# A change to a kernel

A Trainium2 kernel in Tile. Each change is traced through the code before it is run; then its result is given, and at the end why.

## The inputs

From the reference program:

~~~python
D_MODEL = 1024
BATCH = 1
SEQ = 256
DEPTH = 2
CTX_LEN = 256
GRID_W = 64
EPS = 1e-6
BR_WIDTH = D_MODEL // 2
N_BRANCH = 3
DA_SUB = 64
DA_VDIM = 2 * DA_SUB
DA_HEADS = BR_WIDTH // DA_VDIM
DA_QK = DA_HEADS * 2 * DA_SUB
BLOCK_Q = 128
ROPE_BASE = 10000.0
ROPE_NF = DA_SUB // 4
HY_WIDTH = BR_WIDTH
HY_SHORT = 3
HY_BANDS = 16
HY_EMB = 1 + 2 * HY_BANDS
HY_HIDDEN = 64
HY_TARGET = 1e-2
HY_FAST_DECAY = 0.3
HY_SLOW_DECAY = 1.5
HY_MIN_DECAY = math.log(HY_TARGET) / HY_SLOW_DECAY
HY_MAX_DECAY = math.log(HY_TARGET) / HY_FAST_DECAY
GM_WIDTH = BR_WIDTH
GM_GROUPS = 8
GM_CHUNK = 128
COL_K = 0
COL_V = COL_K + DA_QK
COL_Q = COL_V + BR_WIDTH
COL_GA = COL_Q + DA_QK
COL_HY = COL_GA + BR_WIDTH
COL_GB = COL_HY + 3 * HY_WIDTH
COL_GM = COL_GB + BR_WIDTH
COL_GC = COL_GM + 2 * GM_WIDTH
COL_MG = COL_GC + BR_WIDTH
COL_END = COL_MG + N_BRANCH * D_MODEL
N_HEADS = 16
HEAD_DIM = 64
ATTN_DIM = N_HEADS * HEAD_DIM
ROT_DIM = HEAD_DIM // 4
ROPE_THETA = 500000.0
D_FF = 2816
def setup_inputs(seed=0):
    out = dict(first_inputs(seed))
    for name, value in second_inputs(seed + 1).items():
        if name != "x":
            out[name + "_2"] = value
    return out
def setup_inputs(seed=0):
    import zlib
    import numpy as np
    out = dict(_drawn_inputs(seed))
    spreads = {}
    factors = {'da_lambda': 5.81,
     'da_subln': 4.72,
     'hy_short_b': 3.471,
     'gm_ln_g': 8.0,
     'gm_ln_b': 8.0,
     'gm_bs': 2.708,
     'ffn1_norm_2': 5.003,
     'mix_norm_2': 7.568,
     'ffn2_norm_2': 5.536,
     'kv_norm_2': 8.0,
     'final_norm_2': 2.722}
    for name, (base, spread) in spreads.items():
        noise = np.random.default_rng([zlib.crc32(name.encode()), seed]).standard_normal(out[name].shape)
        drawn = base * np.exp(spread * noise) if base else spread * noise
        out[name] = __import__('jax').numpy.asarray(drawn.astype(out[name].dtype))
    for name, factor in factors.items():
        out[name] = (out[name] * factor).astype(out[name].dtype)
    return out
~~~

## The kernel

This version passes the check below. Parts that the changes do not touch are left out, as marked.

~~~python
import math
from contextlib import ExitStack, nullcontext
import numpy as np
import concourse.bass as bass
import concourse.tile as tile
from concourse import mybir
from concourse.masks import make_identity
from concourse._compat import with_exitstack
F32 = mybir.dt.float32
F32R = mybir.dt.float32r
BF16 = mybir.dt.bfloat16
AF = mybir.ActivationFunctionType
OP = mybir.AluOpType
AX = mybir.AxisListType
EPS = 1e-6
CK, CV, CQ, CGA, CHY, CGB, CGM, CGC, CMG = 0, 512, 1024, 1536, 2048, 3584, 4096, 5120, 5632
DFF = 2816
GAP = 2600.0
GAP2 = 1000.0
LAM_INIT = [0.8 - 0.6 * math.exp(-0.3 * l) for l in range(2)]
def r32(ap):
    return ap.bitcast(F32)
@with_exitstack
def model(ctx: ExitStack, tc: tile.TileContext, I, COL, out, dump=None):
    nc = tc.nc
    PE, ACT, DVE, POOL, SP = nc.tensor, nc.scalar, nc.vector, nc.gpsimd, nc.sync
    dump = dump or (lambda name, ap: None)
    keep = ctx.enter_context(tc.tile_pool(name="keep", bufs=1))
    wp = ctx.enter_context(tc.tile_pool(name="weights", bufs=1))
    psA = ctx.enter_context(tc.tile_pool(name="psA", bufs=4, space=bass.MemoryType.PSUM))
    psB = ctx.enter_context(tc.tile_pool(name="psB", bufs=1, space=bass.MemoryType.PSUM))
    def bank(shape=(128, 512), tag="aux"):
        return psB.tile(list(shape), F32, name=tag, tag=tag, bufs=2 if tag == "aux" else 1)
    def mbank():
        return psA.tile([128, 512], F32, name="mm", tag="mm")
    bg, owed = [], [0.0]
    def step():
        try:
            owed[0] += next(bg[0])
        except StopIteration:
            bg.pop(0)
    def tick(ns):
        owed[0] = max(owed[0] - ns, 0.0) if bg else 0.0
        if bg and owed[0] == 0.0:
            step()
    def drain():
        while bg:
            step()
        owed[0] = 0.0
    ident = keep.tile([128, 128], F32, name="ident")
    make_identity(nc, ident)
    cols = keep.tile([128, I["cols"].shape[1]], F32, name="cols")
    SP.dma_start(cols, I["cols"])
    def col(name, l=None, n=None):
        o, w = COL[name if l is None else f"{name}{l}"]
        return cols[:, o:o + w] if n is None else cols[:, o + n:o + n + 1]
    mhalf = keep.tile([128, 8], F32, name="mhalf")
    POOL.memset(mhalf, -0.5)
    def xtile(shape=(128, 2, 1024), dt=F32):
        return keep.tile(list(shape), dt, name="xs", tag="xs")
    pool = ctx.enter_context(tc.tile_pool(name="work", bufs=1))
    def w2(shape=(128, 512)):
        return pool.tile(list(shape), F32, name="w2", tag="w2", bufs=4)
    def pm(shape=(128, 512)):
        return pool.tile(list(shape), F32, name="pm", tag="pm", bufs=3)
    def sqd(shape=(128, 256)):
        return pool.tile(list(shape), F32, name="sqd", tag="sqd", bufs=2)
    def small(w=1, tag="small"):
        return pool.tile([128, w], F32, name=tag, tag=tag, bufs=8)
    def slot(tag, shape, dt=F32):
        return pool.tile(shape, dt, name=tag, tag=tag, bufs=1)
    def st(shape, dt=F32R):
        return pool.tile(shape, dt, name="st", tag="st", bufs=4)
    last_split = [None, None]
    def split(hi, lo, src):
        last_split[:] = ACT.activation(hi, src, AF.Copy), DVE.tensor_tensor(lo, src, r32(hi), op=OP.subtract)
    rawalloc, hlalloc, early = [], [], []
    def rawload(W, k0, kbn, c0, n):
        raw = rawalloc.pop(0) if rawalloc else wp.tile([128, 4, 512], F32, name="raw", tag="raw", bufs=2)
        SP.dma_start(raw[:, :kbn, :n],
                     W[k0 * 128:(k0 + kbn) * 128, c0:c0 + n].rearrange("(k p) n -> p k n", p=128))
        return raw
    def wload(W, k0, kbn, c0, n):
        raw = rawload(W, k0, kbn, c0, n)
        got = []
        for s in range(0, kbn, 2):
# ... lines 87 to 89 left out
            else:
                hi = wp.tile([128, 2, 512], F32R, name="hi", tag="hi", bufs=4)
                lo = wp.tile([128, 2, 512], F32R, name="lo", tag="lo", bufs=4)
# ... lines 93 to 97 left out
    def mm3(o, xh, xl, hi, lo, start, stop):
        PE.matmul(o, lhsT=xh, rhs=hi, start=start, stop=False)
        PE.matmul(o, lhsT=xh, rhs=lo, start=False, stop=False)
        last_mm[0] = PE.matmul(o, lhsT=xl, rhs=hi, start=False, stop=stop)
    def lin(W, KB, c0, n, xs_, evac, tmajor=0, last=None, ready=lambda t: None):
        ps = [mbank() for _ in xs_]
        halves = []
        def go(t, half):
            for kb, hi, lo in half:
                xh, xl = xs_[t](kb)
                mm3(ps[t][:, :n], xh, xl, hi, lo, kb == 0, kb == KB - 1)
            tick(len(half) * n * 1.27)
# ... lines 110 to 162 left out
    def mm3_T(o, wh, wl, xh, xl, start, stop, skip=False):
        PE.matmul(o, lhsT=wh, rhs=xh, start=start, stop=False, skip_group_check=skip)
        PE.matmul(o, lhsT=wh, rhs=xl, start=False, stop=False, skip_group_check=skip)
        last_mm[0] = PE.matmul(o, lhsT=wl, rhs=xh, start=False, stop=stop, skip_group_check=skip)
    def linM(W, c0, x, evac):
        raw = rawalloc.pop(0) if rawalloc else wp.tile([128, 4, 512], F32, name="raw", tag="raw", bufs=2)
        SP.dma_start(raw.rearrange("p a (b n) -> p (a b) n", n=256), W[:, c0:c0 + 256].rearrange("(k p) n -> p k n", p=128))
        ps = [mbank().rearrange("p (u t) -> p u t", t=256) for _ in range(2)]
        for s in (0, 1):
            hi = wp.tile([128, 2, 512], F32R, name="hi", tag="hi", bufs=4)
            lo = wp.tile([128, 2, 512], F32R, name="lo", tag="lo", bufs=4)
# ... lines 174 to 186 left out
    def joined(d, ps):
        ACT.activation(d, ps[:, 1, :], AF.Copy)
        DVE.tensor_tensor(d, d, ps[:, 0, :], op=OP.add)
    def transpose4(src, tag="tr"):
        ps = bank(tag=tag)
        for i, s in enumerate(src):
            PE.transpose(ps[:, i * 128:(i + 1) * 128], s, ident)
        return ps[:, :len(src) * 128].rearrange("p (a b) -> p a b", b=128)
    powers = []
    def rsqrt(a, b, eps, tag="rstd"):
        r = pool.tile([128, 1], F32, name=tag, tag=tag, bufs=8 if tag == "rstdb" else 6)
        if b is None:
            DVE.tensor_scalar(r, a, eps, None, op0=OP.add)
        else:
            DVE.scalar_tensor_tensor(r, a, eps, b, op0=OP.add, op1=OP.add)
        powers.append(POOL.tensor_tensor(r, r, mhalf[:, :1], op=OP.pow))
        return r
    def norm_rstd(src, xn):
        s2 = small(2)
        for q in range(2):
            ACT.activation(xn[q], src[:, q * 512:(q + 1) * 512], AF.Square, scale=1.0 / 32, accum_out=s2[:, q:q + 1])
        return rsqrt(s2[:, 0:1], s2[:, 1:2], EPS, "rstdb")
    def halves_of(h):
        return h if isinstance(h, tuple) else (h[:, 0], h[:, 1])
    def unit_tok(h, t):
        hi, lo = halves_of(h)
        return lambda kb: (hi[:, kb, t * 128:(t + 1) * 128], lo[:, kb, t * 128:(t + 1) * 128])
    def unit_T(h):
        return lambda kb: (h[:, 0, kb, :], h[:, 1, kb, :])
    def unit_dst(h, t, q):
        hi, lo = halves_of(h)
        c = slice(t * 128, (t + 1) * 128)
        return hi[:, 4 * q:4 * q + 4, c], lo[:, 4 * q:4 * q + 4, c]
    H = keep.tile([128, 2, 2, 8, 256], F32R, name="H")
    def second_half(*shape):
        n = math.prod(shape)
        names = "abcd"[:len(shape)]
        return H[:, 1].rearrange("p a k t -> p (a k t)")[:, :n].rearrange(
            f"p ({' '.join(names)}) -> p {' '.join(names)}", **dict(zip(names, shape)))
    def first():
        xin = I["x"][0].rearrange("(j p) d -> p j d", p=128)
        cin = I["ctx"][0].rearrange("(j p) d -> p j d", p=128)
        xs = xtile()
        SP.dma_start(xs, xin)
        crow = pool.tile([128, 2, 1024], F32, name="crow")
        ones = pool.tile([128, 128], F32, name="ones")
        POOL.memset(ones, 1.0)
        cfull = pool.tile([128, 8, 32], F32, name="cfull")
# ... lines 235 to 244 left out
        def ada(l, js, mod, full=False):
            for j in js:
                ps = mbank() if full is False else bank()
                for k0 in (0, 4):
                    if full is not False:
                        raw = full.pop(0) if isinstance(full, list) else rawload(I["ada_w"][l], k0, 4, j * 512, 512)
                        quad = [(k0 + i, raw[:, i, :]) for i in range(4)]
                    else:
                        quad = []
                        for i, tag in enumerate(("hi", "lo")):
                            raw = wp.tile([128, 2, 512], F32, name=tag, tag=tag, bufs=4)
                            kk = k0 + 2 * i
                            SP.dma_start(raw, I["ada_w"][l][kk * 128:(kk + 2) * 128, j * 512:(j + 1) * 512]
                                         .rearrange("(k p) n -> p k n", p=128))
                            quad += [(kk, raw[:, 0, :]), (kk + 1, raw[:, 1, :])]
# ... lines 260 to 279 left out
        def cond_rows():
            cf = crow.rearrange("p u k -> p (u k)")
            for i in range(4):
                c = cf[:, i * 512:(i + 1) * 512]
                t = w2()
                ACT.activation(t, c, AF.Tanh, scale=0.5)
                DVE.scalar_tensor_tensor(c, t, 1.0, c, op0=OP.add, op1=OP.mult)
        def cond_cols(jobs, place):
            blocks = [(job, b) for job in jobs for b in range(4)]
            loaded = []
            for i in range(len(blocks) + 2):
                if i < len(blocks):
                    (l, n, nu, d), b = blocks[i]
                    wt = place()
                    SP.dma_start(wt, I["ada_t"][l][(n + b) * 128:(n + b + 1) * 128, :])
                    loaded.append(wt)
                if i >= 2:
                    (l, n, nu, d), b = blocks[i - 2]
                    wt = loaded.pop(0)
                    for u in range(nu):
                        junk = pool.tile([128, 1024], BF16, name="w2", tag="w2", bufs=4)
                        DVE.tensor_tensor_reduce(junk, wt, crow[:, u, :], scale=0.5, scalar=0.0, op0=OP.mult, op1=OP.add,
                                                 accum_out=d[:, b, u:u + 1])
                    if b == 3:
                        bias = col("ada_b", l)[:, n:n + 4].unsqueeze(2).to_broadcast([128, 4, nu])
                        DVE.tensor_tensor(d[:, :, :nu], d[:, :, :nu], bias, op=OP.add)
                        if 8 <= n < 16:
                            g = col("norm_pre", l)[:, n - 8:n - 4]
                            DVE.scalar_tensor_tensor(d, d, 1.0, g.unsqueeze(2).to_broadcast([128, 4, 2]), op0=OP.add, op1=OP.mult)
                    yield 2200.0 * nu
                else:
                    yield GAP
        def gate_cols(mod):
            return mod[:, 2].rearrange("p (j b) u -> p j b u", j=2)
        def ada_gate(l, cols_, gt):
            npb = []
            for j in range(2):
                npb.append(w2())
                SP.dma_start(npb[j], I["norm_post"][l:l + 1, j * 512:(j + 1) * 512].partition_broadcast(128))
            yield 2 * GAP
            for j in range(2):
                for u in range(gt.shape[1]):
                    ps = transpose4([cols_[:, j, b, u:u + 1].to_broadcast([128, 128]) for b in range(4)])
                    DVE.tensor_tensor(gt[:, u, j * 512:(j + 1) * 512], ps.rearrange("p a b -> p (a b)"), npb[j], op=OP.mult)
                    yield GAP
        def reduced_sin(a, n, ps, b, f):
            DVE.tensor_scalar(a, ps, b, f, op0=OP.add, op1=OP.mult)
            M = 12582912.0
            DVE.tensor_scalar(n, a, 0.15915494309189535, M, op0=OP.mult, op1=OP.add)
            DVE.tensor_scalar(n, n, -M, None, op0=OP.add)
            for c_ in (6.28125, 0.0019350051879882812, 3.019916050561733e-07):
                DVE.scalar_tensor_tensor(a, n, -c_, a, op0=OP.mult, op1=OP.add)
            DVE.tensor_scalar(a, a, 3.1415925, -3.1415925, op0=OP.min, op1=OP.max)
            ACT.activation(a, a, AF.Sin)
        def hyena_filter(l):
            after = nullcontext if l else lambda: tc.issue_after(last_mm[0].ins)
            if l == 0:
                yield 5 * GAP
            wk = slot(("s1", "s2")[l], [128, 4, 512])
            zt, w1, w2_ = wk[:33, 2, 0:256], wk[:33, 1, 0:64], wk[:64, 1, 64:128]
            SP.dma_start(zt, I["zt"])
            SP.dma_start(w1, I["hy_f_w1"][l])
            SP.dma_start(w2_, I["hy_f_w2"][l])
            w3 = st([128, 2, 512], F32)
            SP.dma_start(w3[:64], I["hy_f_w3"][l].rearrange("k (c n) -> k c n", c=2))
            room = st([128, 2, 512], F32)
            win = [w2(), w2()]
            for tb in range(2):
                SP.dma_start(win[tb], I["win"][:, tb, :])
            yield 3 * GAP
            hid, hid2 = wk[:64, 0, 0:256], wk[:64, 3, 0:256]
            for i, (w, x, a) in enumerate(((w1, zt, hid), (w2_, hid, hid2))):
                ps = bank()
                with after():
                    PE.matmul(ps[0:64, 0:256], lhsT=w, rhs=x, start=True, stop=True)
                reduced_sin(a, wk[:64, 3 * i, 256:512], ps[0:64, 0:256], col(f"hy_f_b{i + 1}_", l)[0:64],
                            col(f"hy_f_freq{i}_", l)[0:64])
                yield 3 * GAP
            A = [pool.tile([128, 2, 512], F32R, name=n, tag=n) for n in ("wh", "wl")]
            B = [st([128, 2, 512]), st([128, 2, 512])]
            fs = [wk[:, 2, :], room[:, 0, :]]
            for tb in range(2):
                h = [(wk[:, 0, :], room[:, 1, :])[tb], wk[:, 1, :]]
                for c in range(2):
                    ps = bank()
                    with after():
                        PE.matmul(ps, lhsT=hid2[:, tb * 128:(tb + 1) * 128], rhs=w3[:64, c, :], start=True, stop=True)
                    DVE.tensor_tensor(h[c], ps, win[tb], op=OP.mult)
                    yield GAP
                if tb == 0:
                    DVE.memset(h[1][0:1, :], 0.0)
                for D, op, f in ((A, OP.add, fs[0]), (B, OP.subtract, fs[1])):
                    DVE.tensor_tensor(f, h[0], h[1], op=op)
                    split(D[0][:, tb, :], D[1][:, tb, :], f)
                for hc in h:
                    ACT.activation(hc, hc, AF.Square)
                DVE.tensor_tensor(h[0], h[0], h[1], op=OP.add)
            yield 2 * GAP
            pk = bank((128, 4, 2), "po")
            with after():
                for tb, h2 in enumerate((wk[:, 0, :], room[:, 1, :])):
                    for b in range(4):
                        PE.matmul(pk[:, b, :], lhsT=h2[:, b * 128:(b + 1) * 128], rhs=ones[:, 0:2],
                                  start=tb == 0 and b == 0, stop=tb == 1 and b == 3, skip_group_check=True)
            rk = pool.tile([128, 4], F32, name="rk", tag="rk")
            kk = small(4)
            DVE.tensor_copy(kk.unsqueeze(2), pk[:, :, 0:1])
            POOL.tensor_tensor(rk, kk, mhalf[:, :4], op=OP.pow)
            yield 2 * GAP
            Fh, Fl = st([128, 2, 512]), st([128, 2, 512])
            with after():
                POOL.dma_start(Fh, I["Fh"])
                POOL.dma_start(Fl, I["Fl"])
            yield 2 * GAP
            Ksp = slot(("s2", "s1")[l], [128, 4, 512])
            K256 = pool.tile([128, 512], F32, name="K256", tag="K256")
            for i in range(4):
                D = A if i < 2 else B
                ps = bank()
                c = slice(i * 128, (i + 1) * 128)
                with after():
                    for tb in range(2):
                        mm3(ps, Fh[:, tb, c], Fl[:, tb, c], D[0][:, tb, :], D[1][:, tb, :], tb == 0, tb == 1)
                ACT.activation(Ksp[:, i, :], ps, AF.Copy)
                yield GAP
            ps = bank()
            for tb in range(2):
                for hl in range(2):
                    PE.matmul(ps[0:1, :], lhsT=Fh[:, tb, 256:257], rhs=A[hl][:, tb, :],
                              start=tb == 0 and hl == 0, stop=tb == 1 and hl == 1)
            DVE.tensor_copy(K256, Ksp[:, 0, :])
            DVE.tensor_copy(K256[0:1, :], ps[0:1, :])
            DVE.memset(Ksp[0:1, 2, :], 0.0)
            D, G = st([128, 2, 512]), st([128, 2, 4, 128])
            POOL.dma_start(D, I["D"])
            POOL.dma_start(G, I["G"])
            spec[:] = [D, G, Ksp, K256, rk]
            yield GAP
        def normT(src):
            xn = [pm(), pm()]
            r = norm_rstd(src, xn)
            for q in range(2):
                DVE.tensor_scalar(xn[q], src[:, q * 512:(q + 1) * 512], r, None, op0=OP.mult)
                yield q, transpose4([xn[q][:, i * 128:(i + 1) * 128] for i in range(4)], ("tr", "po")[q])
        def modulate(xh, mod, u, h, k0):
            for k in range(k0, k0 + 4, 2):
                f = w2((128, 2, 256))
                for i in range(2):
                    if i:
                        ACT.activation(f[:, i, :], xh[:, k + i, :], AF.Identity, scale=mod[:, 1, k + i, u:u + 1],
                                       bias=mod[:, 0, k + i, u:u + 1])
                    else:
                        DVE.tensor_scalar(f[:, i, :], xh[:, k + i, :], mod[:, 1, k + i, u:u + 1],
                                          mod[:, 0, k + i, u:u + 1], op0=OP.mult, op1=OP.add)
                split(h[:, 0, k:k + 2, :], h[:, 1, k:k + 2, :], f)
        rests = []
        def make_h(src, j, mod, u, h):
            xn = [pm(), pm()]
            r = norm_rstd(src, xn)
            for q in range(2):
                DVE.tensor_scalar(xn[q], src[:, q * 512:(q + 1) * 512], r, None, op0=OP.mult)
            def rest():
                yield (5000, 1000, 6000, 4000)[2 * u + j]
                for q in range(2):
                    with tc.high_priority():
                        with tc.issue_after(last_mm[0].ins):
                            ps = transpose4([xn[q][:, i * 128:(i + 1) * 128] for i in range(4)], ("tr", "po")[q])
                        f = w2((128, 4, 128))
                        for i in range(4):
                            kb = 4 * q + i
                            if i % 2:
                                ACT.activation(f[:, i, :], ps[:, i, :], AF.Identity, scale=mod[:, 1, kb, u:u + 1],
                                               bias=mod[:, 0, kb, u:u + 1])
                            else:
                                DVE.tensor_scalar(f[:, i, :], ps[:, i, :], mod[:, 1, kb, u:u + 1],
                                                  mod[:, 0, kb, u:u + 1], op0=OP.mult, op1=OP.add)
                        split(*unit_dst(h, j, q), f)
                    if q: yield 0
            rests.append(rest())
            bg.append(rests[-1])
        def made(n):
            while any(r in bg for r in rests[:n]):
                step()
        def silu2(ps):
            t = w2()
            if len(ps.shape) == 3:
                t = t[:, :ps.shape[1] * ps.shape[2]].rearrange("p (b t) -> p b t", t=ps.shape[2])
            ACT.activation(t, ps, AF.Tanh, scale=0.5)
            DVE.scalar_tensor_tensor(t, t, 1.0, ps, op0=OP.add, op1=OP.mult)
            return t
        spec = []
        def layer(l, hs, last, hooks, mid=None, beside=None):
            W = I["w_in"][l]
            nu = 1 if last else 2
            T = 256 * nu
# ... lines 475 to 477 left out
            def zT(c0, evac, mid=None):
                linT(W, 8, c0, 4, movs, T, evac, mid)
# ... lines 480 to 484 left out
            def conv(blk, ps, y):
                sw = [col(f"sw{l}_{j}", n=blk) for j in range(3)]
                z = w2()[:, :T]
                ACT.activation(z, ps, AF.Copy)
                ACT.activation(y, z, AF.Identity, scale=sw[1], bias=col("sb", l, blk))
                y3 = y.rearrange("p (u t) -> p u t", t=256)
                z3 = z.rearrange("p (u t) -> p u t", t=256)
                DVE.scalar_tensor_tensor(y3[:, :, 1:], z3[:, :, :255], sw[0], y3[:, :, 1:], op0=OP.mult, op1=OP.add)
                DVE.scalar_tensor_tensor(y3[:, :, :255], z3[:, :, 1:], sw[2], y3[:, :, :255], op0=OP.mult, op1=OP.add)
            def conv_to(blk, dst):
                def f(b0, m, ps):
                    for i in range(m):
                        conv(blk + b0 + i, ps[:, i, :], dst[:, b0 + i, :])
                return f
            zT(CHY + 512, conv_to(4, u_), mid)
            def v_evac(b0, m, ps):
                for i in range(m):
                    y = pm()[:, :T]
                    conv(8 + b0 + i, ps[:, i, :], y)
                    DVE.tensor_tensor(u_[:, b0 + i, :], u_[:, b0 + i, :], y, op=OP.mult)
            zT(CHY + 1024, v_evac)
            def spectra():
# ... lines 507 to 509 left out
                for u in range(nu):
# ... lines 511 to 514 left out
                    eos.append(eo)
                yield 3 * GAP
                for u, eo in enumerate(eos):
                    for i in range(2):
                        ps = transpose4([eo[:, i, b, :] for b in range(4)])
                        ps = ps.rearrange("p a b -> p (a b)")
                        split(uT[:, u, 0, i, :], uT[:, u, 1, i, :], ps)
                        yield GAP
                    Yh = slot("s2", [128, 4, 512], F32R) if last else xtile((128, 4, 512), F32R)
                    Yl = [pool.tile([128, 2, 512], F32R, name=n, tag=n) for n in ("wh", "wl")]
                    for p in range(2):
                        U = []
# ... lines 527 to 534 left out
                        for o, (a, b_, op) in ((p, (kr, ki, OP.subtract)), (2 + p, (ki, kr2, OP.add))):
                            y, z = w2(), w2()
                            DVE.tensor_tensor(y, U[0], a, op=OP.mult)
                            DVE.tensor_tensor(z, U[1], b_, op=OP.mult)
                            DVE.tensor_tensor(y, y, z, op=op)
                            split(Yh[:, o, :], Yl[o // 2][:, o % 2, :], y)
                        yield (3, 5)[p] * GAP
                    ends = []
                    for fs in ((0, 3), (1, 2)):
# ... lines 544 to 546 left out
                        ends.append(ps)
                    y, front, back = w2(), w2(), w2()
                    ACT.activation(y, ends[0], AF.Copy)
                    DVE.tensor_tensor(front, y, ends[1], op=OP.add)
                    DVE.tensor_tensor(back, y, ends[1], op=OP.subtract)
                    yield 3 * GAP
                    for b0 in (0, 2):
                        ps = transpose4([e[:, b * 128:(b + 1) * 128] for b in (b0, b0 + 1) for e in (front, back)],
                                        ("tr", "po")[b0 // 2])
                        for b in (b0, b0 + 1):
                            us_ = u_[:, b, u * 256:(u + 1) * 256]
                            DVE.tensor_scalar(us_, us_, col("hy_bias", l, b), None, op0=OP.mult)
                            for i, d in enumerate((us_[:, 0:128], us_[:, 128:256][:, ::-1])):
                                DVE.scalar_tensor_tensor(d, ps[:, 2 * (b - b0) + i, :], rk[:, b:b + 1], d,
                                                         op0=OP.mult, op1=OP.add)
                        yield 2 * GAP
            conv_ = spectra()
            bg.append(conv_)
            if l == 0:
                SP.dma_start(rope, I["rope"])
                SP.dma_start(crow, I["crow"].partition_broadcast(128))
            lp = w2((128, 4, 64))
            SP.dma_start(lp, I["da_lambda"][l:l + 1].partition_broadcast(128))
            lpp = lp.rearrange("p (a b) d -> p a b d", b=2)
            lr = w2((128, 2, 64))
            DVE.tensor_tensor(lr, lpp[:, :, 0, :], lpp[:, :, 1, :], op=OP.mult)
            ls = small(2)
# ... lines 574 to 576 left out
            nlam = pool.tile([128, 1], F32, name="nlam", tag="nlam")
            DVE.scalar_tensor_tensor(nlam, le[:, 1:2], -LAM_INIT[l], le[:, 0:1], op0=OP.add, op1=OP.subtract)
            sub = pool.tile([128, 1], F32, name="sub", tag="sub")
# ... lines 580 to 583 left out
            def qk_evac(dst):
                def f(t, ps):
# ... lines 586 to 590 left out
                    p3 = ps.rearrange("p (h d) -> p h d", d=64)
                    y = w2((128, 8, 64))
                    DVE.tensor_tensor(y, p3, sn, op=OP.mult)
                    DVE.tensor_tensor(dst[:, t, :].rearrange("p (h d) -> p h d", d=64), p3, cs, op=OP.mult)
# ... lines 595 to 605 left out
                on.append(slot("s1", [128, 4, T]) if last else xtile((128, 4, T)))
# ... lines 607 to 643 left out
                def weights(h, t, p_):
                    nkb = p_.shape[1] // 128
                    pw = transpose4([p_[:, i * 128:(i + 1) * 128] for i in range(nkb)])
                    wt = slot(("wh", "wl")[t % 2], [128, 4, 128])[:, :nkb, :]
                    ACT.activation(wt, pw, AF.Copy)
                    return h, t, wt
# ... lines 650 to 662 left out
                def out(h, t, o):
                    ACT.activation(on[0][:, h, t * 128:(t + 1) * 128], transpose4([o])[:, 0, :], AF.Copy, scale=sub)
# ... lines 665 to 691 left out
            def gb_evac(b0, m, ps):
                x = x0[:, b0:b0 + m, :]
                DVE.tensor_tensor(x, x, silu2(ps), op=OP.mult)
# ... lines 695 to 714 left out
            def gv_evac(t, ps):
                g = vn[:, t, :]
                ACT.activation(g, ps, AF.Gelu)
                bs = small(6, "smg")
                DVE.bn_stats(bs, g)
                mv = small(2, "smg")
                DVE.bn_aggr(mv, bs)
                r = rsqrt(mv[:, 1:2], None, EPS)
                DVE.scalar_tensor_tensor(g, g, mv[:, 0:1], lng, op0=OP.subtract, op1=OP.mult)
                DVE.scalar_tensor_tensor(g, g, r, lnb, op0=OP.mult, op1=OP.add)
# ... lines 725 to 727 left out
            for i in range(2):
                SP.dma_start(bt[i * 64:(i + 1) * 64], I["gm_bs"][l].rearrange("(b i) q -> i b q", i=2)[i:i + 1].partition_broadcast(64))
            vb = vn.rearrange("p t (b q) -> p b t q", q=128)
            def gu_evac(b0, m, ps):
                ACT.activation(uu[:, b0:b0 + m, :], ps, AF.Gelu)
# ... lines 733 to 742 left out
            def gc_evac(b0, m, ps):
                x = uu[:, b0:b0 + m, :]
                DVE.tensor_tensor(x, x, silu2(ps), op=OP.mult)
                x = x.rearrange("p b (t q) -> p b t q", q=128)
                DVE.tensor_tensor(vb[:, b0:b0 + m], vb[:, b0:b0 + m], x, op=OP.mult)
# ... lines 748 to 750 left out
            def merge(i, gh, gl, first_, last_):
                gm = [(0, T, lambda kb: (gh[:, kb, :], gl[:, kb, :]))]
                for n in range(2):
                    sg = mg[:, 8:12, :] if last else slot("s1" if i else "s0", [128, 4, T])
                    def mg_evac(b0, m, ps):
                        ACT.activation(sg[:, b0:b0 + m, :], ps, AF.Tanh, scale=0.5)
                    zT(CMG + i * 1024 + n * 512, mg_evac)
                    while later:
                        later.pop(0)()
                    if hooks:
                        hooks.pop(0)()
                    def wb_evac(b0, m, ps):
# ... lines 763 to 770 left out
                        def to_h():
                            for u in range(nu):
                                split(H[:, u, 0, f0:f0 + m, :], H[:, u, 1, f0:f0 + m, :], d[:, :, u * 256:(u + 1) * 256])
                        if last_ and n:
                            to_h()
                        elif last_:
# ... lines 777 to 780 left out
            def gpair(i):
                if last and i < 2:
                    return room[:, 8 * i:8 * i + 4, :], room[:, 8 * i + 4:8 * i + 8, :]
                if i == 1:
                    pair = slot("s45", [128, 2, 4, T], F32R)
                    return pair[:, 0], pair[:, 1]
                return slot("s8", [128, 4, T], F32R), slot(("s0", "", "s7")[i], [128, 4, T], F32R)
            gh, gl = gpair(0)
            for b in range(4):
                split(gh[:, b, :], gl[:, b, :], gB[:, b, :])
            merge(1, gh, gl, True, False)
            while heads_ in bg:
                step()
            gh, gl = gpair(1)
# ... lines 795 to 797 left out
            def ga_evac(b0, m, ps):
                o = on[0][:, b0:b0 + m, :]
                DVE.tensor_tensor(o, o, silu2(ps), op=OP.mult)
# ... lines 801 to 804 left out
            merge(0, gh, gl, False, True)
            drain()
            return [H[:, u] for u in range(nu)]
        def tail(l, hm, gt, res, done):
            nu = len(hm)
            toks = [unit_tok(h, t) for h in hm for t in range(2)]
            ssq = [small(2) for _ in toks]
            y = slot("s45", [128, len(toks), 1024])
            def ev(n):
                def f(t, ps):
                    u, j = divmod(t, 2)
                    c = slice(n * 512, (n + 1) * 512)
                    ACT.activation(y[:, t, c], ps, AF.Square, scale=1.0 / 32, accum_out=ssq[t][:, n:n + 1])
                    DVE.tensor_tensor(y[:, t, c], ps, gt[:, u, c], op=OP.mult)
                    if n == 1:
                        r = rsqrt(ssq[t][:, 0:1], ssq[t][:, 1:2], 16 * EPS)
                        for c in (slice(0, 512), slice(512, 1024)):
                            DVE.scalar_tensor_tensor(res[u][:, j, c], y[:, t, c], r, res[u][:, j, c], op0=OP.mult, op1=OP.add)
                        done(u, j)
                return f
            room, room2 = slot("mg", [128, 4, 2, 512], F32R), slot("s0", [128, 2, 2, 512], F32R)
            more = [(room[:, 0], room[:, 1]), (room[:, 2], room[:, 3]), (room2[:, 0], room2[:, 1]),
                    tuple(slot(t, [128, 2, 512], F32R) for t in ("wh", "wl"))]
            W = I["w_out"][l]
            if nu == 2:
                for n in range(2):
                    lin(W, 8, n * 512, 512, toks, ev(n), tmajor=4 * n, last=more if n else None)
                return
            ps = [[mbank() for _ in toks] for _ in range(2)]
            def go(t, n, halves):
                for half in halves:
                    for kb, hi, lo in half:
                        mm3(ps[n][t], *toks[t](kb), hi, lo, kb == 0, kb == 7)
                    tick(1300)
            parts = [(n, wload(W, k0, 4, n * 512, 512)) for k0, n in ((0, 0), (0, 1))]
            hlalloc.extend(more)
            parts += [(n, wload(W, k0, 4, n * 512, 512)) for k0, n in ((4, 0), (4, 1))]
            for t in range(2):
                for i, (n, halves) in enumerate(parts):
                    go(t, n, halves)
                    if i > 1:
                        with tc.high_priority():
                            ev(n)(t, ps[n][t])
        def newmod():
            return pool.tile([128, 4, 8, 2], F32, name="mod", tag="mod", bufs=2)
        cs = slot("s45", [128, 2, 1024])
        xh = [slot("s7", [128, 8, 256]), slot("s8", [128, 8, 256])]
        mod0, mod1 = newmod(), newmod()
        big = slot("mg", [128, 2, 4, 512])
        rawalloc.append(slot("s1", [128, 4, 512]))
        held = [slot("s0", [128, 4, 512]), slot("s2", [128, 4, 512]), big[:, 0], big[:, 1]]
        hs = [H[:, 0], H[:, 1]]
        def norm0(u, s):
            for j in range(2):
                for q, ps in normT(s[:, j, :]):
                    ACT.activation(xh[u][:, 4 * q:4 * q + 4, j * 128:(j + 1) * 128], ps, AF.Copy)
# ... lines 861 to 863 left out
        early.append(wload(I["w_in"][0], 0, 4, CHY + 512, 512))
        SP.dma_start(cs, cin)
        with tc.issue_after(last_split[0].ins):
            modulate(xh[0], mod0, 0, hs[0], 0)
        norm0(1, cs)
        modulate(xh[1], mod0, 1, hs[1], 0)
        bg.append(hyena_filter(0))
        def mid0():
            rawalloc.extend(held)
            raws = [rawload(I["ada_w"][0], k0, 4, j * 512, 512) for j in (1, 3) for k0 in (0, 4)]
            with tc.high_priority():
                ada(0, (1, 3), mod0, raws)
            return lambda: tc.issue_after(last_ada[0].ins)
        def mid1():
            for u in range(2):
                modulate(xh[u], mod0, u, hs[u], 4)
        mid = mid0, mid1, [(u * 256, 256, unit_T(h)) for u, h in enumerate(hs)]
        rope = pool.tile([128, 2, 2, 64], F32, name="rope", tag="rope")
        gt = []
        def beside0():
            cond_rows()
            yield GAP
            jobs = [(1, 4 * j, 2, mod1[:, j // 2, (j % 2) * 4:(j % 2) * 4 + 4, :]) for j in range(4)]
            jobs += [(0, 16 + 4 * j, 2, gcols[0][:, j]) for j in range(2)]
            yield from cond_cols(jobs, lambda: st([128, 1024], F32))
        gcols = [gate_cols(mod0)]
        def gt0():
            drain()
            list(hyena_filter(1))
            gt.append(slot("s2", [128, 2, 1024]))
            bg.append(ada_gate(0, gcols[0], gt[0]))
        hooks = [lambda: None] * 4 + [gt0]
        hm = layer(0, hs, False, hooks, mid, beside0)
        xs = xtile()
        SP.dma_start(xs, xin)
        res = [xs, slot("s7", [128, 2, 1024])]
        SP.dma_start(res[1], cin)
        def done0(u, j):
            make_h(res[u][:, j, :], j, mod1, u, hs[u])
        tail(0, hm, gt[0], res, done0)
        made(2)
        dump("xs0", xs)
        gt.clear()
        room = slot("mg", [128, 4, 1024])
        places = iter([room[:, i % 4, :] for i in range(8)])
        gcols[0] = gate_cols(mod1)
        bg.append(cond_cols([(1, 16 + 4 * j, 1, gcols[0][:, j]) for j in range(2)], lambda: next(places)))
        def gt1():
            gt.append(slot("s2", [128, 1, 1024]))
            bg.append(ada_gate(1, gcols[0], gt[0]))
        hm = layer(1, hs, True, [lambda: None] * 4 + [gt1])
        g1 = slot("s8", [128, 1024])
        SP.dma_start(g1, I["ffn1_norm_2"][0:1].partition_broadcast(128))
        then = norm_to_h(xs, g1)
        tail(1, hm, gt[0], [xs], lambda u, j: then(j))
        dump("xs1", xs)
        return xs
    rs, pending = {}, {}
    def scaled(x, g, j, r):
        xn = [w2(), w2()]
        for q in range(2):
            c = slice(q * 512, (q + 1) * 512)
            DVE.scalar_tensor_tensor(xn[q], x[:, j, c], r, g[:, c], op0=OP.mult, op1=OP.mult)
        return xn
    def normed(x, g, j):
        with tc.high_priority():
            rs[j] = norm_rstd(x[:, j], [w2(), w2()])
            return scaled(x, g, j, rs[j])
    def turned(xn, h, j):
        for q in range(2):
            with tc.issue_after(last_mm[0].ins):
                ps = transpose4([xn[q][:, i * 128:(i + 1) * 128] for i in range(4)], ("tr", "po")[q])
            split(*unit_dst(h, j, q), ps)
    def norm_to_h(x, g):
        def f(j):
            xn = normed(x, g, j)
            def rest():
                yield (4500, 2000)[j]
                with tc.high_priority():
                    turned(xn, H[:, 0], j)
                yield 0.0
            pending[j] = rest()
            bg.append(pending[j])
        return f
    def ready(j):
        while pending.get(j) in bg:
            step()
    def second(xs):
        rot = pool.tile([128, 2, 2, 16], F32, name="rot", tag="rope")
        SP.dma_start(rot, I["rot"])
        gains = [0]
        def gain(row):
            gains[0] ^= 1
            g = slot(("s2", "s1")[gains[0]], [128, 1024])
            SP.dma_start(g, row.partition_broadcast(128))
            return g
        def ffn(Wg, Wu, Wd, beside, then):
            h = H[:, 0]
            if beside:
                bg.append(beside())
            toks = [unit_tok(h, t) for t in range(2)]
            hid = [slot(n, [128, 2, 8, 256], F32R) for n in ("mg", "s45")] + [H[:, 1]]
            sg = {}
            def g0_evac(t, ps):
                sg[t] = w2()
                ACT.activation(sg[t], ps, AF.Silu)
            def u0_evac(t, ps):
                DVE.tensor_tensor(sg[t], sg[t], ps, op=OP.mult)
                pt = transpose4([sg[t][:, i * 128:(i + 1) * 128] for i in range(4)])
                split(*unit_dst(hid[0], t, 0), pt)
            lin(Wg, 8, 0, 512, toks, g0_evac, tmajor=4, ready=ready)
            lin(Wu, 8, 0, 512, toks, u0_evac)
            for n0 in range(512, DFF, 256):
                g, u = w2((128, 2, 256)), pm((128, 2, 256))
                def g_evac(b, ps):
                    joined(g[:, b], ps)
                    if b:
                        ACT.activation(g, g, AF.Silu)
                linM(Wg, n0, h, g_evac)
                def u_evac(b, ps):
                    joined(u[:, b], ps)
                    if b:
                        DVE.tensor_tensor(u, u, g, op=OP.mult)
                        k = n0 // 128
                        d = hid[k // 8]
                        split(d[:, 0, k % 8:k % 8 + 2, :], d[:, 1, k % 8:k % 8 + 2, :], u)
                linM(Wu, n0, h, u_evac)
            drain()
            then = then()
            ht = [lambda kb, t=t: unit_tok(hid[kb // 8], t)(kb % 8) for t in range(2)]
            rawalloc.append(slot("s0", [128, 4, 512]))
            for c in range(2):
                def d_evac(t, ps):
                    x = xs[:, t, c * 512:(c + 1) * 512]
                    DVE.scalar_tensor_tensor(x, ps, 0.5, x, op0=OP.mult, op1=OP.add)
                    if c:
                        then(t)
# ... lines 1001 to 1004 left out
        def rotary(y, j, nh):
            v = y.rearrange("p (h d) -> p h d", d=64)
            cs = rot[:, j, 0, None, :].to_broadcast([128, nh, 16])
            sn = rot[:, j, 1, None, :].to_broadcast([128, nh, 16])
            t = sqd((128, nh, 16))
            DVE.tensor_tensor(t, v[:, :, 0:16], sn, op=OP.mult)
            DVE.tensor_tensor(v[:, :, 0:16], v[:, :, 0:16], cs, op=OP.mult)
            for i in range(2):
                DVE.tensor_tensor(v[:, :, i * 8:(i + 1) * 8], v[:, :, i * 8:(i + 1) * 8],
                                  t[:, :, (1 - i) * 8:(2 - i) * 8], op=OP.add)
        def attention(hkv, hq, Wk, ck, Wv, cv, Wq, cq, mask, Wo, then):
            tq = [unit_tok(hq, t) for t in range(2)]
            tkv = tq if hkv is hq else [unit_tok(hkv, t) for t in range(2)]
            mk = slot("K256", [128, 2, 256])
            SP.dma_start(mk, I["masks"][:, mask])
            ho = slot("mg", [128, 2, 8, 256], F32R)
            k, q, v = {}, {}, {}
            def proj(W, c0, toks, d, scale, rotate, tmajor):
                def f(t, ps):
                    ACT.activation(d[:, t, :], ps, AF.Copy, scale=scale)
                    if rotate:
                        rotary(d[:, t, :], t, 8)
                lin(W, 8, c0, 512, toks, f, tmajor, ready=ready if toks is tq else lambda t: None)
                return d
            stacks = {}
            def stack(s, d, g):
                ps = transpose4([s[:, t, (2 * g + i) * 128:(2 * g + i + 1) * 128] for i in range(2) for t in range(2)])
                ps = ps.rearrange("p (i t) b -> p i (t b)", t=2)
                for m, (a, b_) in enumerate(((slice(0, 64), slice(64, 128)), (slice(64, 128), slice(0, 64)))):
                    ACT.activation(d[a, :, m, :], ps[a], AF.Copy)
                    DVE.tensor_tensor(d[b_, :, m, :], ps[a], r32(d[a, :, m, :]), op=OP.subtract)
            def kstacks(hf):
                for g in range(2):
                    room = second_half(12, 256) if g else slot("s45", [128, 12, 256], F32R)
                    stacks[hf, g] = [room[:, 4 * i:4 * i + 4, :].rearrange("p (i m) t -> p i m t", m=2) for i in range(3)]
                    stack(k[hf], stacks[hf, g][0], g)
                    yield GAP2
            def heads(hf):
                for g in range(2):
# ... lines 1044 to 1047 left out
                    yield GAP2
                pT = pTs[hf] = [short[:, hf], slot(("s1", "s0")[hf], [128, 4, 4, 128])]
                def scores(t, g, i):
                    nk = 128 * (t + 1)
# ... lines 1052 to 1068 left out
                def weights(t, g, i, s):
                    pt = transpose4([s[:, m, b * 128:(b + 1) * 128] for m in range(2) for b in range(t + 1)])
                    ACT.activation(pT[t][:, 2 * g + i, :2 * (t + 1), :], pt, AF.Copy)
                begun = []
                for u in [(t, g, i) for t in range(2) for g in range(2) for i in range(2)] + [None] * 2:
                    if len(begun) == 2 or not u:
                        weights(*begun.pop(0))
                    if u:
                        begun.append((*u, scores(*u)))
                    yield GAP2
            def values(hf):
                pT = pTs[hf]
                for t in range(2):
                    po = bank((128, 4, 128), "po")
                    for i in range(4):
                        for b in range(t + 1):
                            for m in range(2):
                                PE.matmul(po[64 * m:64 * m + 64, i, :], lhsT=v[hf][:, b, (2 * i + m) * 64:(2 * i + m + 1) * 64],
                                          rhs=pT[t][:, i, m * (t + 1) + b, :], start=b == 0, stop=b == t)
                    split(*unit_dst(ho, t, hf), po)
                    yield GAP2
# ... lines 1090 to 1101 left out
            def out(t, c, parts):
                for half in parts[c]:
                    for kb, hi, lo in half:
                        xh, xl = toks[t](kb)
                        mm3(po[2 * t + c], xh, xl, hi, lo, kb == 0, kb == 7)
                    tick(1300)
            def add(t):
                with tc.high_priority():
                    for c in range(2):
                        x = xs[:, t, c * 512:(c + 1) * 512]
                        DVE.tensor_tensor(x, x, po[2 * t + c], op=OP.add)
                    then(t)
# ... lines 1114 to 1129 left out
        def FFN(w, l, then, beside=None):
            ffn(I[f"ffn{w}_w_gate_2"][l], I[f"ffn{w}_w_up_2"][l], I[f"ffn{w}_w_down_2"][l], beside, then)
        def to_norm(row):
            return lambda: norm_to_h(xs, gain(row))
# ... lines 1134 to 1136 left out
        W = I["a_w_qkv_2"][0]
# ... lines 1138 to 1142 left out
        def shared():
            g = gain(I["kv_norm_2"].unsqueeze(0))
            for j in range(2):
                turned(scaled(xs, g, j, rs[j]), hkv, j)
                yield GAP
        FFN(1, 1, to_norm(I["mix_norm_2"][1:2]), shared)
        W = I["kv_w_2"]
# ... lines 1150 to 1154 left out
            def f(j):
                halves = [slice(q * 512, (q + 1) * 512) for q in range(2)]
                xg = w2()
                DVE.tensor_tensor(xg, xs[:, j, halves[0]], g[:, halves[0]], op=OP.mult)
                r = norm_rstd(xs[:, j], [pm(), pm()])
                y = [w2(), w2()]
                ACT.activation(y[0], xg, AF.Copy, scale=r)
                DVE.scalar_tensor_tensor(y[1], xs[:, j, halves[1]], r, g[:, halves[1]], op0=OP.mult, op1=OP.mult)
                for c, y_ in zip(halves, y):
                    SP.dma_start(ov[:, j, c], y_)
# ... lines 1165 to 1167 left out
def _round12(x):
    b = np.ascontiguousarray(x, np.float32).view(np.uint32).astype(np.uint64)
    b = (b + 0x7FF + ((b >> 12) & 1)) & 0xFFFFF000
    return b.astype(np.uint32).view(np.float32)
def _pair(x):
    x = np.asarray(x, np.float64).astype(np.float32)
    hi = _round12(x)
    return hi, (x - hi).astype(np.float32)
def _consts():
# ... lines 1177 to 1183 left out
    rope = np.stack([cs, sn], 1).astype(np.float32)
# ... lines 1185 to 1187 left out
    C, S = np.cos(th), -np.sin(th)
    S[:, 0] = np.where(t % 2, -1.0, 1.0)
    F = np.concatenate([C[:, 0::2], C[:, 1::2], S[:, 0::2], S[:, 1::2]], 1)
    c["Fh"], c["Fl"] = [a.reshape(2, 128, 512).transpose(1, 0, 2) for a in _pair(F)]
    th = np.pi * ((2 * t[:128, None] + 1) * f[None, :] % 1024) / 512.0
    C, S = np.cos(th), -np.sin(th)
    S[:, 0] = np.where(t[:128] % 2, 1.0, -1.0)
    D = np.concatenate([C[:, 0::2], C[:, 1::2], S[:, 0::2], S[:, 1::2]], 1)
# ... lines 1196 to 1207 left out
    win = np.exp(-(tl * deltas).astype(np.float64)).astype(f4)
# ... lines 1209 to 1222 left out
    parts, at, n = [], {}, 0
    def put(name, v):
        nonlocal n
        v = np.asarray(v).reshape(-1)
        if v.size < 128:
            v = np.concatenate([v, np.zeros(128 - v.size, np.float32)])
        v = v.reshape(-1, 128).T
        parts.append(v)
        at[name] = (n, v.shape[1])
        n += v.shape[1]
# ... lines 1233 to 1246 left out
_INS = ["x", "ctx", "ada_w", "norm_post", "w_in", "da_lambda", "hy_f_w1", "hy_f_w2", "hy_f_w3",
# ... lines 1248 to 1250 left out
def _arrays(inputs):
    arrays = {n: np.ascontiguousarray(inputs[n]) for n in _INS}
    arrays["cols"], at = _layout(inputs)
    arrays["ada_t"] = np.ascontiguousarray(np.asarray(inputs["ada_w"]).transpose(0, 2, 1))
    arrays["crow"] = np.concatenate([np.asarray(inputs["c"]).reshape(1, -1), np.asarray(inputs["c_ctx"]).reshape(1, -1)], 1)
    arrays["wsT"] = np.ascontiguousarray(np.asarray(inputs["gm_ws"]).transpose(0, 3, 1, 2))
    arrays.update(_consts())
    return arrays, at
def kernel(**inputs):
    import concourse.bacc as _bacc
    from concourse.bass_utils import run_bass_kernel_spmd as _run
    nc = _bacc.Bacc("TRN2", target_bir_lowering=False, num_devices=1, dynamic_dma_scratch_size=8192)
    arrays, at = _arrays(inputs)
    I = {n: nc.dram_tensor(f"in_{n}", a.shape, F32, kind="ExternalInput").ap() for n, a in arrays.items()}
    out = nc.dram_tensor("out_0", (1, 256, 1024), F32, kind="ExternalOutput").ap()
    with tile.TileContext(nc) as tc:
        model(tc, I, at, out)
    r = _run(nc, [{f"in_{n}": a for n, a in arrays.items()}], core_ids=[0])
    return r.results[0]["out_0"]
~~~

## The check

Each version is built for the chip and then run in the instruction-level simulator with its race detector on. The run must end, and the outputs must be finite and agree with the reference within bounds. A version can fail by a data race, a semaphore race, a deadlock, NaN or inf, wrong values, a read of memory that it has not written, or a refusal by the build. The simulator fills memory that was never written with NaN and refuses most reads of bytes that still belong to an earlier tile. Tile gives a tile its slot at its first write; tiles of one tag take their slots in the order in which the code first writes them, while other ready work may be reordered; a deadlock over slots is found when the kernel is built. The race detector takes semaphore waits and drains, with what follows from them, as order. Queue order serves between TensorE's matmuls and transposes, except in the row-tile case below; on another engine it does not order a compute instruction's write after an earlier compute instruction's read, whatever the distance. It also counts as data races, when nothing orders them, two engines on one PSUM bank and 32-partition quadrant, reads included; two matmuls from different row tiles of one tiling mode into one bank and quadrant; and two Pool instructions in which different Q7 cores both read or both write the same 16 partitions, the cores being counted from each operand's start partition. A wait on an engine's compute instruction covers its earlier compute instructions. Most reads of SBUF or PSUM bytes last written under another tensor's name are refused, padding included.

## Change 1, to the kernel above

~~~diff
--- before.py
+++ after.py
@@ -331,11 +331,12 @@
                 DVE.scalar_tensor_tensor(a, n, -c_, a, op0=OP.mult, op1=OP.add)
             DVE.tensor_scalar(a, a, 3.1415925, -3.1415925, op0=OP.min, op1=OP.max)
             ACT.activation(a, a, AF.Sin)
-        def hyena_filter(l):
+        def hyena_filter(l, ready=None):
             after = nullcontext if l else lambda: tc.issue_after(last_mm[0].ins)
+            gap = (GAP, GAP / 2)[l]
             if l == 0:
-                yield 5 * GAP
-            wk = slot(("s1", "s2")[l], [128, 4, 512])
+                yield 5 * gap
+            wk = slot(("s1", "s8")[l], [128, 4, 512])
             zt, w1, w2_ = wk[:33, 2, 0:256], wk[:33, 1, 0:64], wk[:64, 1, 64:128]
             SP.dma_start(zt, I["zt"])
             SP.dma_start(w1, I["hy_f_w1"][l])
@@ -343,10 +344,7 @@
             w3 = st([128, 2, 512], F32)
             SP.dma_start(w3[:64], I["hy_f_w3"][l].rearrange("k (c n) -> k c n", c=2))
             room = st([128, 2, 512], F32)
-            win = [w2(), w2()]
-            for tb in range(2):
-                SP.dma_start(win[tb], I["win"][:, tb, :])
-            yield 3 * GAP
+            yield 3 * gap
             hid, hid2 = wk[:64, 0, 0:256], wk[:64, 3, 0:256]
             for i, (w, x, a) in enumerate(((w1, zt, hid), (w2_, hid, hid2))):
                 ps = bank()
@@ -354,7 +352,13 @@
                     PE.matmul(ps[0:64, 0:256], lhsT=w, rhs=x, start=True, stop=True)
                 reduced_sin(a, wk[:64, 3 * i, 256:512], ps[0:64, 0:256], col(f"hy_f_b{i + 1}_", l)[0:64],
                             col(f"hy_f_freq{i}_", l)[0:64])
-                yield 3 * GAP
+                yield 3 * gap
+            while ready is not None and not ready:
+                yield GAP
+            win = [w2(), w2()]
+            for tb in range(2):
+                SP.dma_start(win[tb], I["win"][:, tb, :])
+            yield gap
             A = [pool.tile([128, 2, 512], F32R, name=n, tag=n) for n in ("wh", "wl")]
             B = [st([128, 2, 512]), st([128, 2, 512])]
             fs = [wk[:, 2, :], room[:, 0, :]]
@@ -365,7 +369,7 @@
                     with after():
                         PE.matmul(ps, lhsT=hid2[:, tb * 128:(tb + 1) * 128], rhs=w3[:64, c, :], start=True, stop=True)
                     DVE.tensor_tensor(h[c], ps, win[tb], op=OP.mult)
-                    yield GAP
+                    yield gap
                 if tb == 0:
                     DVE.memset(h[1][0:1, :], 0.0)
                 for D, op, f in ((A, OP.add, fs[0]), (B, OP.subtract, fs[1])):
@@ -374,7 +378,7 @@
                 for hc in h:
                     ACT.activation(hc, hc, AF.Square)
                 DVE.tensor_tensor(h[0], h[0], h[1], op=OP.add)
-            yield 2 * GAP
+            yield 2 * gap
             pk = bank((128, 4, 2), "po")
             with after():
                 for tb, h2 in enumerate((wk[:, 0, :], room[:, 1, :])):
@@ -385,12 +389,12 @@
             kk = small(4)
             DVE.tensor_copy(kk.unsqueeze(2), pk[:, :, 0:1])
             POOL.tensor_tensor(rk, kk, mhalf[:, :4], op=OP.pow)
-            yield 2 * GAP
+            yield 2 * gap
             Fh, Fl = st([128, 2, 512]), st([128, 2, 512])
             with after():
                 POOL.dma_start(Fh, I["Fh"])
                 POOL.dma_start(Fl, I["Fl"])
-            yield 2 * GAP
+            yield 2 * gap
             Ksp = slot(("s2", "s1")[l], [128, 4, 512])
             K256 = pool.tile([128, 512], F32, name="K256", tag="K256")
             for i in range(4):
@@ -401,7 +405,7 @@
                     for tb in range(2):
                         mm3(ps, Fh[:, tb, c], Fl[:, tb, c], D[0][:, tb, :], D[1][:, tb, :], tb == 0, tb == 1)
                 ACT.activation(Ksp[:, i, :], ps, AF.Copy)
-                yield GAP
+                yield gap
             ps = bank()
             for tb in range(2):
                 for hl in range(2):
@@ -414,7 +418,7 @@
             POOL.dma_start(D, I["D"])
             POOL.dma_start(G, I["G"])
             spec[:] = [D, G, Ksp, K256, rk]
-            yield GAP
+            yield gap
         def normT(src):
             xn = [pm(), pm()]
             r = norm_rstd(src, xn)
@@ -889,7 +893,6 @@
         gcols = [gate_cols(mod0)]
         def gt0():
             drain()
-            list(hyena_filter(1))
             gt.append(slot("s2", [128, 2, 1024]))
             bg.append(ada_gate(0, gcols[0], gt[0]))
         hooks = [lambda: None] * 4 + [gt0]
@@ -900,7 +903,10 @@
         SP.dma_start(res[1], cin)
         def done0(u, j):
             make_h(res[u][:, j, :], j, mod1, u, hs[u])
+        ready = []
+        bg.append(hyena_filter(1, ready))
         tail(0, hm, gt[0], res, done0)
+        ready.append(0)
         made(2)
         dump("xs0", xs)
         gt.clear()
~~~

### Trace

1. The hunks, in order.
- Head of `hyena_filter`: new parameter `ready`; `gap` is 2600 for l=0 and 1300 for l=1; `wk` of layer 1 moves from tag "s2" to tag "s8".
- The two `win` tiles (tag "w2", 4 slots) and their SP DMAs leave the place after `room`.
- After the two `reduced_sin` trips: a loop that yields while `ready` is empty, then the `win` tiles and DMAs, then a new yield.
- The remaining hunks in the function rename `GAP` to `gap` in yields.
- `gt0` loses `list(hyena_filter(1))`.
- `hyena_filter(1, ready)` is appended to `bg` before `tail(0, ...)`; `ready.append(0)` follows the tail. Touches tags "s8", "st", "w2", "small", "wh", "wl", "s1", "rk", "K256", PSUM "aux" and "po", and the list `spec`.

2. Layer 0. `ready is not None` is false, so the loop is skipped, and `gap` equals `GAP`. Both `win[tb]` are written by DMA before `DVE.tensor_tensor(h[c], ps, win[tb], ...)` reads them. `reduced_sin` takes no "w2" tile. The `win` tiles live for a shorter span than before, with one extra yield of 2600. Nothing is read unwritten here.

3. Queue order in `bg` for layer 1. `layer` ends with `drain()`, so `bg` is empty when the filter is appended and it sits at `bg[0]`. `step()` advances only `bg[0]`. Ticks in `tail` run part one: the writes to `wk`, `w3` (st tile 1), the allocation of `room` (st tile 2), and two matmuls into "aux". The generator then spins on `yield GAP`. Each spin returns to `tick`, so the trace goes on. The four `make_h` calls append `rests[0..3]` behind the filter, and none of them advances during the tail.

4. Can the trace spin for ever? That needs a loop over `step()`, such as `drain()` or `made`, before `ready.append(0)`. The printed `tail` lines for nu=2 call only `lin`, with the default `ready=lambda t: None`, and `ev`. The body of `lin` is partly left out. In the printed lines, `made(2)` comes after the append.

5. Is "s8" free for `wk`? In layer 0, `gpair(0)` takes "s8" for `gh`, which `merge(1, ...)` reads; `gpair(1)` uses "s45". `gpair(2)` has no printed call. All those readers are traced before the tail, so `wk` gets the slot once they finish. The sizes match: [128,4,512] fp32 is 8 KiB, as is `xh`. The last reads of `wk` are the `pk` matmuls on `wk[:, 0, :]`. The next printed tenant is `g1`, after layer 1. The move also keeps `wk` away from `gt[0]`, which holds "s2" through the tail.

6. `made(2)` steps `bg[0]` until `rests[0]` and `rests[1]` leave `bg`, so the whole second part of the filter is traced first. At that point every `make_h` has already run its first half: `xn = [pm(), pm()]`, the Square into `xn`, and the scaling. This gives eight "pm" tiles for 3 slots. Tile 4 (second `make_h`, q=1) needs the slot of tile 1, which is read only by the transposes in `rests[0]`.

7. What changed in the trace order? Before the change, `rests[0]` was at `bg[0]` and ticks traced it during the tail, between the `make_h` calls. Now all four are traced after the filter. The "pm" chain alone still resolves if ready work can be reordered: rest 0 frees tiles 1 and 2, tile 4 is written, and so on. The open question is whether the rests now wait on something that itself waits on "pm".

8. Tag "w2", 4 slots, first written in code order. `rest` takes `f = w2((128, 4, 128))`, and these tiles now come after `win[0]` and `win[1]`. The `win` DMAs need only free slots. That leaves two slots for `f` while `win` is live, and each `f` is freed by its `split`. This tag does not close a cycle.

9. Tag "po", 1 slot. Code order is now `pk` of the filter, then the q=1 transposes of rest 0, rest 1, rest 2 and rest 3. So `xn[1]` of any `make_h` is released only after `pk` has been written and copied out by `DVE.tensor_copy(kk.unsqueeze(2), pk[:, :, 0:1])`. The q=0 transposes use "tr" and are free of this.

10. What does `pk` need? It needs `h2`, the squared `h` sums. `ACT.activation(hc, hc, AF.Square)` overwrites `h[0]` and `h[1]` after the adds into `f` have read them. For tb=0, `f` = `fs[0]` takes `h0+h1` and `split(A...)` reads it. The Squares need only the two `tensor_tensor` reads. For tb=1, `DVE.tensor_tensor(f, h[0], h[1], op=add)` rewrites `fs[0]`, so it must wait for tb=0's `split(A[0][:, 0, :], A[1][:, 0, :], f)`. The Square of `room[:, 1, :]` waits on that add, and `pk` reads `room[:, 1, :]`. Hence `pk` needs the first writes of `A`.

11. `A` lives on "wh" and "wl", one slot each. In `tail`, `more` ends with `tuple(slot(t, ...) for t in ("wh", "wl"))` and is passed as `last=more` with `tmajor=4` for n=1. These tiles precede `A` in code order. How `lin` fills them is left out. The call passes four pairs, which covers all 8 k-blocks, so the pair is read by the matmuls of every token tile t=0..3. Those matmuls write four "mm" banks, `ps = [mbank() for _ in xs_]`, freed by the n=0 evacuations, which use no "pm". The PE work therefore finishes without any `make_h`, and "wh"/"wl" are released. Then `A`, `pk` and `kk` follow, and "po" passes to rest 0. No cycle forms along this path. For rest 0 and rest 1 the `issue_after(last_mm[0].ins)` edge points at filter matmuls, which have the same needs.

12. Do blocked "pm" writes stall an engine? A tile waiting for a slot holds back only its dependants. `res` updates precede `done`, and "rstdb" (8 slots) and "small" (8 slots: four `ssq`, four `s2`, then `kk`) remain. `kk` is the ninth "small" tile and needs one release. `ssq[0]` is freed by `rsqrt` in `ev(1)`, which is independent of "pm". But `kk` is first written after the `s2` tiles in code order, and each `s2` is written by `ACT.activation(xn[q], ..., accum_out=s2[:, q:q + 1])`, which also first writes a "pm" tile.

13. Slots by hand. Tiles 1 and 2 (mh0) and tile 3 (mh1, q0) take the three slots. Rest 0, q=0, frees tile 1, and tile 4 is written. Rest 1, q=0, uses "tr" and `f`, but its `f` is third in "w2" order, behind the `f` of rest 0, q=1, whose first write reads the "po" transpose. That transpose needs `pk` released, which needs `kk` written, which follows `s2` of mh2 and mh3. The `s2` of mh2 needs tile 5. Tiles 2, 3 and 4 hold all slots: tile 2 waits on "po". Tile 3's transposes need "tr" (1 slot), freed once rest 0's `f` ops have read it, so tile 3 is freed and tile 5 is written. Tile 6 has no slot, since 2, 4 and 5 are held. Tile 5's transposes need "tr", held by rest 1, q=0, whose `f` is blocked as shown. Tile 7, and with it mh3's `s2`, never comes. The cycle is `kk` → `s2` of mh3 → "pm" → "po" → `kk`.

14. Remaining places, briefly. "st" holds `w3`, `room` and `B` ×2, then `Fh` and `Fl` once `w3` and `room` are freed. `spec` is set before layer 1 starts. No tag grows.

15. Weighing. The slot cycle of step 13 follows from the first-write order on "small", "pm", "po" and "w2", and it does not depend on timing. It is met at build, before any run. Forecast: a deadlock found when the kernel is built.

Verdict before the run: it deadlocks (chance of passing: 17 in 100).

### Result

The version deadlocked.

~~~text
DeadlockException: Deadlock detected!
Tile rot_8252 (needed by I-8253, InstDMACopy from kernel.py::959) is waiting for a slot of tag 'rope' of pool 'work' (bufs=1); all of that tag's slots are held by rope_274.
Tile hi_5062 (needed by I-5064, InstActivation from kernel.py::76) is waiting for a slot of tag 'hi' (without tag= or offset=, a tile's tag is its name) of pool 'weights' (bufs=4); all of that tag's slots are held by hi_4924, hi_4928, hi_4982, hi_4986.
Tile raw_5270 (needed by I-5271, InstDMACopy from kernel.py::80) is waiting for a slot of tag 'raw' (without tag= or offset=, a tile's tag is its name) of pool 'weights' (bufs=2); all of that tag's slots are held by raw_5060, raw_5118.
Tile K256_9772 (needed by I-9773, InstDMACopy from kernel.py::1025) is waiting for a slot of tag 'K256' (without tag= or offset=, a tile's tag is its name) of pool 'work' (bufs=1); all of that tag's slots are held by K256_4825.
Tile po_4882 (needed by I-4883, InstMatmult from kernel.py::193) is waiting for a slot of tag 'po' (without tag= or offset=, a tile's tag is its name) of pool 'psB' (bufs=1); all of that tag's slots are held by po_4807.
Tile pm_4718 (needed by I-4721, InstActivation from kernel.py::207) is waiting for a slot of tag 'pm' (without tag= or offset=, a tile's tag is its name) of pool 'work' (bufs=3); all of that tag's slots are held by pm_4636, pm_4677, pm_4717.
If the tiles on a line above must be live at the same time, raise bufs= for their tag or give some of them another tag.
  line 1272, in kernel: with tile.TileContext(nc) as tc:
~~~

## Trying a fix

Step 13 holds: pm_4636, pm_4677, pm_4717 are its tiles 2, 4, 5; pm_4718 is tile 6; po_4807 is `pk`, po_4882 rest 0, q=1. `kk` must leave "small"; `rk`, free after layer 0's spectra, can take the copy without new space.

~~~diff
--- before.py
+++ after.py
@@ -387,7 +387,6 @@
                                   start=tb == 0 and b == 0, stop=tb == 1 and b == 3, skip_group_check=True)
             rk = pool.tile([128, 4], F32, name="rk", tag="rk")
-            kk = small(4)
-            DVE.tensor_copy(kk.unsqueeze(2), pk[:, :, 0:1])
-            POOL.tensor_tensor(rk, kk, mhalf[:, :4], op=OP.pow)
+            DVE.tensor_copy(rk.unsqueeze(2), pk[:, :, 0:1])
+            POOL.tensor_tensor(rk, rk, mhalf[:, :4], op=OP.pow)
             yield 2 * gap
             Fh, Fl = st([128, 2, 512]), st([128, 2, 512])
~~~

The copy out of `pk` no longer follows the `s2` of the fourth `make_h`, so "po" passes to rest 0 and the "pm" chain moves. The in-place power has the form used in `rsqrt`, and no tag grows. K256_4825 already holding its slot suggests that the rest of the filter was not blocked. The remaining risk is a second cycle in layer 1, where rests 2 and 3 are traced among its own "pm" and "w2" tiles. Chance of passing: 80 in 100.

The patched version passed the check.

The passing run bears out the cause: with `kk` gone from "small", the build orders every tile and the check ends clean, though the patched version was not run on a chip. The patch cures the fault: it breaks the cycle at its scalar link, adds no wait and gives up no part of the change. `pk` still takes "po" ahead of the q=1 transposes, now harmlessly; no other place needs mending.

## Why change 1 failed

The rule is Tile's: tiles of one tag are first written in code order, so a tile can wait on an earlier one that it never reads. In the passing kernel, `rests[0]` stood at `bg[0]` and freed its "pm" tiles during the tail, while `pk` and `kk` were traced earlier, in `gt0`, before any `make_h`. That order kept the filter's tiles ahead of the chain.

On a chip. The build stops while the instructions are being ordered, so no program exists and nothing reaches a chip.

The trace in hindsight. Step 13 decided it, resting on steps 6, 9 and 12. Step 8 goes too far in "This tag does not close a cycle": the "w2" first-write order of `f` is a link of the cycle in step 13, though without it tile 7 would still wait on "po". Step 9 is false in saying that the q=0 transposes are free of this: those of rest 2 wait on "po" through "tr" and "w2". Step 11 is false in saying that `kk` follows and "po" passes to rest 0: in the failing version `kk` is never written, as step 13 found. Step 12 is false in saying that a tile waiting for a slot holds back only its dependants: it also holds back the first writes of later tiles of its tag, as tile 6 holds back tile 7.

Steps 4 and 11 rested on left-out lines of `lin`, step 5 on left-out `gpair` calls. A slot deadlock at build settles step 4: tracing ended. K256_4825 holding its slot settles the left-out part of step 11: its first write copies `Ksp[:, 0, :]`, whose matmuls read `A`, so "wh" and "wl" were released. The patched version keeps `wk` on "s8" and passes, which bears out step 5.

To carry over. When a change places a background generator ahead of the deferred code that frees a small pool tag, recount the first-write order on every tag that the generator, the deferred code or the code that defers it writes, including single-slot PSUM tags and scalar tags like "small", and look for a cycle. The tags need not be shared by all of them: here the filter writes no "pm" tile and the rests write no "small" tile.
